# A change to a kernel

A Trainium2 kernel in Tile for eight cores. Each change is traced through the code before it is run; then its result is given, and at the end why.

## The inputs

From the reference program:

~~~python
D_MODEL = 2048
BATCH = 1
SEQ = 128
DEPTH = 2
DEC_BATCH = 1
DEC_SEQ = 256
PAST_LEN = 128
GRID_W = 64
HEAD_DIM = 64
ATTN_W = D_MODEL // 2
N_HEADS = ATTN_W // HEAD_DIM
N_KV_HEADS = 4
GQA_GROUP = N_HEADS // N_KV_HEADS
KV_W = N_KV_HEADS * HEAD_DIM
POOL_W = D_MODEL // 4
POOL_WINDOWS = (2, 4, 8, 16)
POOL_GROUPS = len(POOL_WINDOWS)
POOL_GW = POOL_W // POOL_GROUPS
CONV_W = D_MODEL // 4
CONV_K = 31
MIX_W = ATTN_W + POOL_W + CONV_W
IN_W = ATTN_W + 2 * KV_W + POOL_W + 2 * CONV_W
WINDOW = 128
BLOCK = 128
D_FF = 4 * D_MODEL
ROPE_BASE = 10000.0
EPS = 1e-6
NEG = -1e30
kernel_name = 'hybrid_pool_swa_conformer_flow_step'
_drawn_inputs = setup_float32
def setup_float32(seed: int = 0) -> dict:
    key = jax.random.key(0)
    ks = jax.random.split(key, 24)
    def nrm(k, shape, scale):
        return jax.random.normal(k, shape, jnp.float32) * scale
    return {
        'x_prompt': nrm(ks[0], (BATCH, SEQ, D_MODEL), 1.0),
        'x_sample': nrm(ks[1], (DEC_BATCH, DEC_SEQ, D_MODEL), 1.0),
        'cache_k': nrm(ks[2], (DEC_BATCH, DEPTH, PAST_LEN, N_KV_HEADS, HEAD_DIM), 1.0),
        'cache_v': nrm(ks[3], (DEC_BATCH, DEPTH, PAST_LEN, N_KV_HEADS, HEAD_DIM), 1.0),
        'c': nrm(ks[4], (DEC_BATCH, D_MODEL), 1.0),
        'c_ctx': nrm(ks[5], (D_MODEL,), 1.0),
        'w_ada': nrm(ks[6], (DEPTH, D_MODEL, 6 * D_MODEL), D_MODEL ** -0.5),
        'b_ada': nrm(ks[7], (DEPTH, 6 * D_MODEL), 0.02),
        'g_pre1': 1.0 + nrm(ks[8], (DEPTH, D_MODEL), 0.02),
        'g_post1': 1.0 + nrm(ks[9], (DEPTH, D_MODEL), 0.02),
        'g_pre2': 1.0 + nrm(ks[10], (DEPTH, D_MODEL), 0.02),
        'g_post2': 1.0 + nrm(ks[11], (DEPTH, D_MODEL), 0.02),
        'w_in': nrm(ks[12], (DEPTH, D_MODEL, IN_W), D_MODEL ** -0.5),
        'sink': nrm(ks[13], (DEPTH, N_HEADS), 0.5),
        'w_pool': nrm(ks[14], (DEPTH, POOL_GROUPS, POOL_GW, POOL_GW), POOL_GW ** -0.5),
        'pool_scale': 1.0 + nrm(ks[15], (DEPTH, POOL_W), 0.1),
        'conv_dw': nrm(ks[16], (DEPTH, CONV_K, CONV_W), CONV_K ** -0.5),
        'conv_b': nrm(ks[17], (DEPTH, CONV_W), 0.02),
        'conv_ln_g': 1.0 + nrm(ks[18], (DEPTH, CONV_W), 0.02),
        'conv_ln_b': nrm(ks[19], (DEPTH, CONV_W), 0.02),
        'w_conv_pw': nrm(ks[20], (DEPTH, CONV_W, CONV_W), CONV_W ** -0.5),
        'w_out': nrm(ks[21], (DEPTH, MIX_W, D_MODEL), MIX_W ** -0.5),
        'w_mlp1': nrm(ks[22], (DEPTH, D_MODEL, D_FF), D_MODEL ** -0.5),
        'w_mlp2': nrm(ks[23], (DEPTH, D_FF, D_MODEL), D_FF ** -0.5),
    }
def setup_float32(seed=0):
    import zlib
    import numpy as np
    out = dict(_drawn_inputs(seed))
    spreads = {}
    factors = {'g_pre1': 2.946,
     'g_post1': 4.326,
     'g_pre2': 4.622,
     'g_post2': 4.843,
     'sink': 64.0,
     'conv_b': 7.116,
     'conv_ln_g': 8.0,
     'conv_ln_b': 8.0,
     'cache_k': 8.0,
     'cache_v': 8.0}
    for name, (base, spread) in spreads.items():
        noise = np.random.default_rng([zlib.crc32(name.encode()), seed]).standard_normal(out[name].shape)
        drawn = base * np.exp(spread * noise) if base else spread * noise
        out[name] = __import__('jax').numpy.asarray(drawn.astype(out[name].dtype))
    for name, factor in factors.items():
        out[name] = (out[name] * factor).astype(out[name].dtype)
    return out
def setup_inputs():
    return {k: jnp.asarray(v).astype(jnp.bfloat16) for k, v in setup_float32(0).items()}
~~~

## The kernel

This version passes the check below.

~~~python
from contextlib import ExitStack
import ml_dtypes
import numpy as np
from concourse import mybir
import concourse.bass as bass
BF = mybir.dt.bfloat16
F16 = mybir.dt.float16
F32 = mybir.dt.float32
ALU = mybir.AluOpType
ACT = mybir.ActivationFunctionType
AX = mybir.AxisListType
G8 = [list(range(8))]
C8 = ("core_a", "core_b", "hbm")
C4 = ("core_a", "core_b")
D = 2048
EPS = 1e-6
INFLIGHT = 4
DMA_RATE = 310.0
EXP_S = 1500
EXP_B = 2500
LAT_S = 2600
LAT_AG = 4800
LAT_A2A = 4800
NADA = 5
def input_shard_spec():
    return {
        "cache_k": (None, None, None, C4, None),
        "cache_v": (None, None, None, C4, None),
        "sink": (None, C8),
        "conv_dw": (None, None, C8),
        "conv_b": (None, C8),
        "conv_ln_g": (None, C8),
        "conv_ln_b": (None, C8),
        "w_mlp1": (None, None, C8),
        "w_mlp2": (None, C8, None),
    }
def _pool_matrix(n, w):
    m = np.zeros((n, n), np.float64)
    for t in range(n):
        lo, hi = max(t - w // 2, 0), min(t - w // 2 + w, n)
        m[lo:hi, t] = 1.0 / (hi - lo)
        m[t, t] -= 1.0
    return m
def _tables():
    pool = np.zeros((4, 128, 5, 128), np.float32)
    for g in range(4):
        w = 2 << g
        pool[g, :, 0, :] = _pool_matrix(128, w)
        mb = _pool_matrix(256, w)
        pool[g, :, 1:3, :] = mb[0:128].reshape(128, 2, 128)
        pool[g, :, 3:5, :] = mb[128:256].reshape(128, 2, 128)
    inv = 10000.0 ** (-np.arange(16) / 16.0)
    n = np.arange(256)
    d = np.arange(64)
    pos = np.where(d[:, None] < 32, (n // 64)[None, :], (n % 64)[None, :])
    ang = pos * inv[d % 16][:, None]
    cos = np.cos(ang)
    sin = np.sin(ang) * np.where((d % 32) < 16, -1.0, 1.0)[:, None]
    rq = np.stack([np.concatenate([cos, cos]), np.concatenate([sin, sin])], 1).astype(np.float32)
    rk = np.stack([cos.T.reshape(2, 128, 64), sin.T.reshape(2, 128, 64)], 0)
    rk = rk.transpose(2, 0, 1, 3).astype(np.float32).copy()
    return pool, rq, rk
def kernel(tc, ins, outs):
    nc = tc.nc
    pool_np, rq_np, rk_np = _tables()
    qi = np.arange(128)
    c_np = np.zeros((128, 1088), np.float32)
    c_np[:, 0:128] = np.eye(128)
    c_np[qi, 128 + (qi ^ 16)] = 1.0
    c_np[:, 256:320] = np.tile(np.eye(64), (2, 1))
    c_np[:, 320:448] = np.where(qi[None, :] <= qi[:, None], 0.0, -1e30)
    c_np[:, 448:576] = np.where(qi[:, None] <= qi[None, :], 0.0, -1e30)
    c_np[0:16:2, 576:704] = 1.0
    c_np[1:16:2, 704:832] = 1.0
    c_np[0:64, 832] = 1.0
    c_np[0:64, 961] = 1.0
    pool_dr = nc.inline_tensor(pool_np.reshape(4 * 128, 640).astype(np.float16), name="pool_tab")
    rope_np = np.concatenate([rq_np.reshape(128, 512), rk_np.reshape(128, 256)], 1)
    rope_dr = nc.inline_tensor(rope_np.astype(np.float16), name="rope_tab")
    c_dr = nc.inline_tensor(c_np.astype(ml_dtypes.bfloat16), name="const_tab")
    pid = nc.sync.partition_id()
    half = pid // 2
    pidp = nc.gpsimd.partition_id()
    with ExitStack() as es:
        cp = es.enter_context(tc.sbuf_pool(name="const", bufs=1))
        wp = es.enter_context(tc.sbuf_pool(name="wts", bufs=1))
        ap_ = es.enter_context(tc.sbuf_pool(name="act", bufs=1))
        pp = es.enter_context(tc.psum_pool(name="ps", bufs=1))
        es.enter_context(tc.manual_schedule(engines={mybir.EngineType.PE, mybir.EngineType.SP}))
        def st(shape, dt, name, bufs=1, pool=None, tag=None):
            return (pool or ap_).tile(shape, dt, name=name, tag=tag or name, bufs=bufs)
        def pbig(name="pb"):
            return pp.tile([128, 512], F32, name=name, tag="big", bufs=5)
        def pmisc(name="pm", dt=F32):
            return pp.tile([128, 512 if dt == F32 else 1024], dt, name=name, tag="misc", bufs=3)
        clk = {"pe": 0.0, "dma": 6000.0}
        events = {}
        hist = []
        def wdma(out, in_, f=1.0):
            i = nc.sync.dma_start(out=out, in_=in_).ins
            if len(hist) >= INFLIGHT:
                tc.add_manual_dep(
                    i, hist[-INFLIGHT], mybir.DependencyInfo(mybir.DependencyClass.Sync, mybir.DependencyReason.DATA), reason="pace"
                )
            hist.append(i.name)
            n = 2
            for d in out.shape:
                n *= d
            clk["dma"] = max(clk["dma"], clk["pe"]) + f * n / DMA_RATE
            return clk["dma"] + 2500.0
        def coll(out, in_, stream, exp=None, **kw):
            with tc.collective(replica_groups=G8, shared_outs=[out], sems=1, stream=stream) as cc:
                (recv,) = cc.sems
                inc = cc.remote_dma_broadcast_einops(out, in_, remote_sem=recv, **kw)
                cc.wait_inc(recv, inc, acquire=[out], expected_ns=exp)
        def run(tasks):
            live = [[p, 0.0, g, None] for p, g in tasks]
            while live:
                best = None
                for t in live:
                    if t[3] is not None:
                        if t[3] not in events:
                            continue
                        t[1] = max(t[1], events[t[3]])
                        t[3] = None
                    if t[1] <= clk["pe"] and (best is None or t[0] < best[0]):
                        best = t
                if best is None:
                    cand = [t[1] for t in live if t[3] is None]
                    assert cand, [t[3] for t in live]
                    clk["pe"] = max(clk["pe"] + 1.0, min(cand))
                    continue
                try:
                    y = next(best[2])
                except StopIteration:
                    live.remove(best)
                    continue
                if y[0] == "ev":
                    best[3] = y[1]
                else:
                    clk["pe"] += y[0]
                    best[1] = clk["pe"] + y[1]
        def done(name, lat=0.0):
            events[name] = clk["pe"] + lat
        nc.scalar.add_instruction(
            mybir.InstLoadActFuncSet(name=nc.get_next_instruction_name(), act_func_set_id=6, engine=mybir.EngineType.Activation, ins=[], outs=[])
        )
        epst = st([128, 1], F32, "epst", pool=cp)
        nc.vector.memset(epst[:], EPS)
        ones32 = st([128, 128], F32, "ones32", pool=cp)
        nc.vector.memset(ones32[:], 1.0)
        cvr = st([128, 2, 16], BF, "cvr", pool=cp)
        nc.scalar.dma_start(out=cvr[:, 0, :], in_=ins["c_ctx"][:].rearrange("(p k) -> p k", p=128))
        nc.scalar.dma_start(out=cvr[:, 1, :], in_=ins["c"][0].rearrange("(p k) -> p k", p=128))
        xr = st([48, D], BF, "xr", pool=wp, tag="w2", bufs=4)
        cb = st([128, 1088], BF, "cb", pool=cp)
        nc.scalar.dma_start(out=cb[:], in_=c_dr[:, :])
        nc.gpsimd.dma_start(out=xr[0:16, :], in_=ins["x_prompt"][0][bass.ds(pidp * 16, 16), :])
        for i in range(2):
            nc.gpsimd.dma_start(out=xr[16 + 16 * i : 32 + 16 * i, :], in_=ins["x_sample"][0][bass.ds(pidp * 16 + 128 * i, 16), :])
        vec = st([12, 256], BF, "vec", pool=cp)
        for l in range(2):
            nc.gpsimd.dma_start(
                out=vec[6 * l : 6 * l + 6, :],
                in_=ins["b_ada"][l].rearrange("(j n) -> j n", j=6)[:, bass.ds(pidp * 256, 256)],
            )
        gv = st([128, 128], BF, "gv", pool=cp)
        for i, nm in enumerate(("g_pre1", "g_post1", "g_pre2", "g_post2")):
            nc.gpsimd.dma_start(out=gv[32 * i : 32 * i + 32, :], in_=ins[nm].rearrange("l (k p) -> (l k) p", p=128))
        idb = cb[:, 0:128]
        mask = cb[:, 320:576].rearrange("p (a b) -> p a b", a=2)
        one2 = cb[0:64, 832:1088].rearrange("p (a b) -> p a b", a=2)
        idh = st([128, 128], F16, "idh", pool=cp)
        nc.vector.tensor_copy(idh[:], cb[:, 0:128])
        cth = st([128, 2, 16], F32, "cth", pool=cp)
        nc.vector.tensor_scalar(cth[:], cvr[:], -40.0, None, op0=ALU.max)
        nc.scalar.activation(cth[:], cth[:], ACT.Exp, scale=-1.0)
        nc.scalar.activation(cth[:], cth[:], ACT.Ln, bias=1.0)
        nc.scalar.activation(cth[:], cth[:], ACT.Exp, scale=-1.0)
        scT = st([128, 16, 2], F16, "scT", pool=cp)
        nc.vector.tensor_tensor(scT[:].rearrange("p k v -> p v k"), cth[:], cvr[:], op=ALU.mult)
        xT = {}
        xps = pmisc("xps", BF)
        for k in range(16):
            nc.tensor.transpose(xps[:, k * 48 : (k + 1) * 48], xr[0:48, k * 128 : (k + 1) * 128], idb[0:48, 0:48])
        xv = xps[:, 0:768].rearrange("p (k c n) -> p c k n", k=16, c=3)
        for c in range(3):
            xT[c] = st([128, 16, 16], F32, f"x{c}", bufs=2)
            nc.vector.tensor_copy(xT[c][:], xv[:, c, :, :])
        vecT = st([128, 2, 12], F32, "vecT", pool=cp)
        gT = st([128, 4, 2, 16], F32, "gT", pool=cp)
        def vectors():
            vps = pmisc("vps", BF)
            for c in range(2):
                nc.tensor.transpose(vps[:, c * 32 : c * 32 + 12], vec[0:12, c * 128 : (c + 1) * 128], cb[0:12, 0:12])
            nc.tensor.transpose(vps[:, 64:192], gv[:], idb)
            nc.vector.tensor_copy(vecT[:], vps[:, 0:64].rearrange("p (c v) -> p c v", c=2)[:, :, 0:12])
            nc.vector.tensor_copy(gT[:].rearrange("p a b c -> p (a b c)"), vps[:, 64:192])
        W = {}
        mods = {}
        def load_ada(l, j):
            tt, ev = [], 0
            for q in range(2):
                t = st([128, 8, 256], BF, "ada", bufs=NADA, pool=wp)
                tt.append(t)
                for u in range(2):
                    src = ins["w_ada"][l].rearrange("(p k) n -> p k n", p=128)
                    ev = wdma(t[:, 4 * u : 4 * u + 4, :], src[:, 8 * q + 4 * u : 8 * q + 4 * u + 4, bass.ds(pid * 256 + j * 2048, 256)])
            W["ada", l, j] = tt
            events["ada", l, j] = ev
        def load_win(l):
            wq = st([128, 16, 128], BF, "wq", bufs=1, pool=wp)
            wag = st([128, 16, 128], BF, "wag", bufs=1, pool=wp)
            wkvp = st([128, 16, 192], BF, "wkvp", bufs=1, pool=wp)
            src = ins["w_in"][l].rearrange("(k p) n -> p k n", p=128)
            for t, o, n, off, key in (
                (wag, 0, 64, pid * 64 + 2048, None),
                (wag, 64, 64, pid * 64 + 2560, "wag"),
                (wkvp, 0, 64, half * 64 + 1024, None),
                (wkvp, 64, 64, half * 64 + 1280, None),
                (wkvp, 128, 64, pid * 64 + 1536, "wkvp"),
                (wq, 0, 128, pid * 128, "wq"),
            ):
                np_ = n // 32
                for q in range(np_):
                    ks = slice(q * 16 // np_, (q + 1) * 16 // np_)
                    ev = wdma(t[:, ks, o : o + n], src[:, ks, bass.ds(off, n)], 2.0)
                if key:
                    events[key, l] = ev
            W["win", l] = (wq, wag, wkvp)
        def load_wout(l):
            wpl = st([128, 4, 128], BF, "wpl", pool=wp)
            wpw = st([128, 4, 512], BF, "wpw", pool=wp, tag="ada", bufs=NADA)
            wraw = st([128, 8, 256], BF, "wraw", pool=wp, tag="ada", bufs=NADA)
            psc = st([128, 4], BF, "psc", pool=wp)
            nc.scalar.dma_start(out=psc[:], in_=ins["pool_scale"][l].rearrange("(g p) -> p g", p=128))
            wdma(wpl[:], ins["w_pool"][l].rearrange("g c d -> c g d"))
            wdma(wpw[:], ins["w_conv_pw"][l].rearrange("(k p) n -> p k n", p=128))
            events["wfold", l] = wdma(wraw[:], ins["w_out"][l].rearrange("(k p) n -> p k n", p=128)[:, 8:16, bass.ds(pid * 256, 256)])
            W["wout", l] = [wpl, wpw, wraw, psc]
        def load_wat(l):
            wat = st([128, D], BF, "wat", pool=wp)
            for q in range(2):
                events["wat", l] = wdma(wat[:, q * 1024 : (q + 1) * 1024], ins["w_out"][l][bass.ds(pid * 128, 128), q * 1024 : (q + 1) * 1024])
            W["wat", l] = wat
        def load_w1(l, i):
            t = st([128, 16, 256], BF, "w1", bufs=4, pool=wp)
            for q in range(4):
                ev = wdma(t[:, 4 * q : 4 * q + 4, :], ins["w_mlp1"][l, 512 * q : 512 * (q + 1), i * 256 : (i + 1) * 256].rearrange("(k p) n -> p k n", p=128))
            W["w1", l, i] = t
            events["w1", l, i] = ev
        def load_w2(l, i):
            t = st([128, 8, 512], BF, "w2", bufs=4, pool=wp)
            for q in range(4):
                ev = wdma(t[:, 2 * q : 2 * q + 2, :], ins["w_mlp2"][l, 256 * q : 256 * (q + 1), i * 512 : (i + 1) * 512].rearrange("(k p) n -> p k n", p=128))
            W["w2", l, i] = t
            events["w2", l, i] = ev
        dwr = st([16, 2, 128], BF, "dwr", pool=cp)
        nc.vector.memset(dwr[:], 0.0)
        cvv = st([6, 64], BF, "cvv", pool=cp)
        skb = st([128, 4], BF, "skb", pool=cp)
        rope = st([128, 768], F16, "rope", pool=cp)
        ptab = st([128, 5, 128], F16, "ptab", pool=cp)
        ckr = st([128, 2, 2, 64], BF, "ckr", pool=cp)
        cvt = st([128, 2, 64], BF, "cvt", pool=cp)
        dwT = st([128, 32], F32, "dwT", pool=cp)
        cvT = st([64, 6], F32, "cvT", pool=cp)
        skc = st([128, 4], BF, "skc", pool=cp)
        perm = st([128, 128], F16, "perm", pool=cp)
        sel = st([16, 2, 128], F32, "sel", pool=cp)
        ckT = st([128, 2, 128], BF, "ckT", pool=cp)
        dg = [st([128, 16, 64], F16, f"dg{l}", pool=cp) for l in range(2)]
        rq = rope[:, 0:512].rearrange("p (a b) -> p a b", a=2)
        rk = rope[:, 512:768].rearrange("p (a b c) -> p a b c", a=2, b=2)
        def tables():
            nc.gpsimd.dma_start(out=rope[:], in_=rope_dr[:, :])
            for l in range(2):
                nc.gpsimd.dma_start(out=dwr[0:15, l, :], in_=ins["conv_dw"][l, 0:30, :].rearrange("(t u) c -> t (u c)", u=2))
            nc.gpsimd.dma_start(out=dwr[15:16, :, 0:64], in_=ins["conv_dw"][:, 30:31, :].rearrange("l o c -> o l c"))
            for i, nm in enumerate(("conv_b", "conv_ln_g", "conv_ln_b")):
                nc.gpsimd.dma_start(out=cvv[2 * i : 2 * i + 2, :], in_=ins[nm][:, :])
            nc.gpsimd.dma_start(out=skb[:], in_=ins["sink"][:, :].rearrange("l h -> (l h)").unsqueeze(0).to_broadcast([128, 4]))
            for u in range(2):
                nc.gpsimd.dma_start(out=ckr[:, :, u, :], in_=ins["cache_k"][0, :, :, 0, :].rearrange("l p d -> p l d"))
            nc.gpsimd.dma_start(out=cvt[:], in_=ins["cache_v"][0, :, :, 0, :].rearrange("l p d -> p l d"))
        def consts():
            yield ("ev", ("adad", 0, 1))
            cps = pmisc("cps", BF)
            for l in range(2):
                nc.tensor.transpose(cps[:, l * 16 : (l + 1) * 16], dwr[0:16, l, :], cb[0:16, 0:16])
            nc.tensor.transpose(cps[0:64, 32:38], cvv[0:6, :], cb[0:6, 0:6])
            nc.vector.tensor_copy(dwT[:], cps[:, 0:32])
            nc.vector.tensor_copy(cvT[:], cps[0:64, 32:38])
            for l in range(2):
                nc.vector.tensor_tensor(
                    dg[l][:],
                    cb[:, 256:320].unsqueeze(1).to_broadcast([128, 16, 64]),
                    dwT[:, l * 16 : (l + 1) * 16].unsqueeze(2).to_broadcast([128, 16, 64]),
                    op=ALU.mult,
                )
            nc.vector.tensor_scalar(skc[:], skb[:], 8.0, None, op0=ALU.mult)
            nc.vector.tensor_copy(perm[:], cb[:, 128:256])
            nc.vector.tensor_copy(sel[:], cb[0:16, 576:832].rearrange("p (a b) -> p a b", a=2))
            tp = pmisc("cktp", BF)
            for l in range(2):
                nc.tensor.transpose(tp[:, l * 128 : (l + 1) * 128], ckr[:, l, :, :].rearrange("p a b -> p (a b)"), idb)
            nc.vector.tensor_copy(ckT[:].rearrange("p a b -> p (a b)"), tp[:, 0:256])
            yield (300, 0)
        def ada(l, chunks):
            nj = len(chunks)
            m = st([128, nj, 2, 2], F32, f"mod{l}_{chunks[0]}", pool=cp)
            for i, j in enumerate(chunks):
                yield ("ev", ("ada", l, j))
                tt = W["ada", l, j]
                ps = pmisc("adaps")
                for c in range(2):
                    for k in range(16):
                        nc.tensor.matmul(ps[:, 2 * c : 2 * c + 2], lhsT=tt[k // 8][:, k % 8, c * 128 : (c + 1) * 128], rhs=scT[:, k, :], start=k == 0, stop=k == 15)
                if (l, j) == (0, 0):
                    vectors()
                nc.vector.tensor_tensor(
                    m[:, i, :, :],
                    ps[:, 0:4].rearrange("p (c v) -> p c v", c=2),
                    vecT[:, :, 6 * l + j : 6 * l + j + 1].to_broadcast([128, 2, 2]),
                    op=ALU.add,
                )
                events["adad", l, j] = clk["pe"] + 900
                yield (860, 0)
            mg = st([128, 8, nj, 2, 2], F32, f"mg{l}_{chunks[0]}", pool=cp)
            coll(mg[:], m[:], "w", EXP_S, repeat="R p j c v -> S p R j c v")
            for i, j in enumerate(chunks):
                o = st([128, 2, 16], F32, f"mo{l}_{j}", pool=cp)
                src = mg[:, :, i, :, :]
                dst = o[:].rearrange("p v (r c) -> p r c v", c=2)
                gi = {1: 0, 2: 1, 4: 2, 5: 3}.get(j)
                if gi is None:
                    nc.vector.tensor_copy(dst, src)
                else:
                    for v in range(2):
                        g = gT[:, gi, l, :].rearrange("p (r c) -> p r c", c=2)
                        if j in (1, 4):
                            nc.vector.scalar_tensor_tensor(dst[:, :, :, v], src[:, :, :, v], 1.0, g, op0=ALU.add, op1=ALU.mult)
                        else:
                            nc.vector.tensor_tensor(dst[:, :, :, v], src[:, :, :, v], g, op=ALU.mult)
                mods[l, j] = o
                done(("mod", l, j), 3500)
            yield (0, 0)
        def fold(l):
            yield ("ev", ("wfold", l))
            wpl, wpw, wraw, psc = W["wout", l]
            psc32 = st([128, 4], F32, "psc32", pool=wp)
            nc.vector.tensor_copy(psc32[:], psc[:])
            wplT = st([128, 4, 128], BF, "wplT", pool=wp)
            tp = pmisc("tp1", BF)
            for g in range(4):
                nc.tensor.transpose(tp[:, g * 128 : (g + 1) * 128], wpl[:, g, :], idb)
            for g in range(4):
                nc.vector.tensor_scalar(wplT[:, g, :], tp[:, g * 128 : (g + 1) * 128], psc32[:, g : g + 1], None, op0=ALU.mult)
            yield (300, 0)
            wpwT = st([128, 4, 512], BF, "wpwT", pool=wp, tag="ada", bufs=NADA)
            for kd in range(4):
                tp = pmisc("tp2", BF)
                for kc in range(4):
                    nc.tensor.transpose(tp[:, kc * 128 : (kc + 1) * 128], wpw[:, kc, kd * 128 : (kd + 1) * 128], idb)
                nc.scalar.copy(wpwT[:, kd, :], tp[:, 0:512])
                yield (300, 300)
            yield (0, 700)
            wpc = st([128, 8, 256], BF, "wpc", pool=wp)
            for R in range(8):
                ps = pmisc("fold")
                g, hh = R // 2, R % 2
                nc.tensor.matmul(ps[0:64, 0:256], lhsT=wplT[:, g, hh * 64 : hh * 64 + 64], rhs=wraw[:, g, :], start=True, stop=True)
                for kd in range(4):
                    nc.tensor.matmul(ps[64:128, 0:256], lhsT=wpwT[:, kd, R * 64 : R * 64 + 64], rhs=wraw[:, 4 + kd, :], start=kd == 0, stop=kd == 3)
                nc.scalar.copy(wpc[:, R, :], ps[:, 0:256])
                yield (750, 200)
            done(("wpwt", l))
            wpr = st([128, 8, 256], BF, "wpr", bufs=1, pool=wp)
            coll(wpr[:], wpc[:], "w", EXP_B, rearrange="R p S n -> S p R n")
            W["wo", l] = wpr[:].rearrange("p r n -> p (r n)")
            done(("wo", l), 5000)
            yield (0, 0)
        def stat1(c, src):
            sq = st([128, 16, 16], F32, f"sq{c}", bufs=1)
            nc.scalar.activation(sq[:].rearrange("p n k -> p k n"), src, ACT.Square)
            red = st([128, 16], F32, f"red{c}", bufs=2)
            nc.vector.tensor_reduce(red[:], sq[:], axis=AX.X, op=ALU.add)
            return red
        def stat2(c, red):
            ps = pmisc("rs")
            nc.tensor.matmul(ps[:, 0:16], lhsT=ones32[:], rhs=red[:], start=True, stop=True)
            r = st([128, 16], F32, f"r{c}", bufs=2)
            nc.scalar.activation(r[:], ps[:, 0:16], ACT.Ln, bias=epst[:], scale=1.0 / D)
            nc.scalar.activation(r[:], r[:], ACT.Exp, scale=-0.5)
            return r[:].unsqueeze(1).to_broadcast([128, 16, 16])
        def mod(l, j, c):
            return mods[l, j][:, 0 if c == 0 else 1, :].unsqueeze(2).to_broadcast([128, 16, 16])
        def prenorm(l, j, c):
            x = xT[c]
            red = stat1(c, x[:])
            yield (0, 1000)
            r = stat2(c, red)
            yield (150, 0)
            yield ("ev", ("mod", l, j + 1))
            xa = st([128, 16, 16], F32, f"xa{c}", tag=f"fg{c}", bufs=1)
            nc.vector.tensor_tensor(xa[:], x[:], mod(l, j + 1, c), op=ALU.mult)
            nc.vector.tensor_tensor(xa[:], xa[:], r, op=ALU.mult)
            h = st([128, 256], F16, f"h{c}", bufs=1)
            nc.vector.tensor_tensor(h[:].rearrange("p (k n) -> p k n", k=16), xa[:], mod(l, j, c), op=ALU.add)
            hT = st([128, 8, 256], F16, f"hT{c}", tag=f"buf{c}", bufs=1)
            coll(hT[:], h[:], c, EXP_B, repeat="R p f -> S p R f")
            W["hT", l, j, c] = hT[:].rearrange("p r (k n) -> p r k n", k=16)
            done(("hT", l, j, c), LAT_AG)
        def post(l, j, c, fs, dt=F32):
            fr = st([128, 8, 256], BF, f"fr{c}", bufs=1)
            coll(fr[:], fs[:], c, EXP_B, rearrange="R p S f -> S p R f")
            yield (0, LAT_A2A)
            ps = pmisc("fsum")
            for R in range(8):
                nc.tensor.matmul(ps[:, 0:256], lhsT=idb, rhs=fr[:, R, :], start=R == 0, stop=R == 7)
            pv = ps[:, 0:256].rearrange("p (k n) -> p k n", k=16)
            fg = st([128, 16, 16], F32, f"fg{c}", bufs=1)
            red = stat1(c, pv)
            nc.vector.tensor_tensor(fg[:], pv, mod(l, j, c), op=ALU.mult)
            yield (1050, 1100)
            r = stat2(c, red)
            nc.vector.tensor_tensor(fg[:], fg[:], r, op=ALU.mult)
            x2 = st([128, 16, 16], dt, f"x{c}" if dt == F32 else f"xo{c}", tag=f"x{c}" if dt == F32 else f"sq{c}", bufs=2 if dt == F32 else 1)
            nc.vector.tensor_tensor(x2[:], fg[:], xT[c][:], op=ALU.add)
            xT[c] = x2
            yield (150, 1400)
        def chain(l, j, c, key, nxt):
            yield ("ev", key)
            yield ("ev", ("mod", l, j))
            fs = W[key]
            yield from post(l, j, c, fs, F32 if nxt else BF)
            if nxt:
                yield from prenorm(nxt[0], nxt[1], c)
            else:
                yield from output(c)
        def evac(c, fs, ps, q):
            dst = fs[:].rearrange("p s (k n) -> p k s n", k=16)[:, 4 * q : 4 * q + 4, :, :]
            src = ps[:, 0:512].rearrange("p (k s n) -> p k s n", k=4, s=8)
            if q % 2:
                nc.vector.tensor_copy(dst, src)
            else:
                nc.scalar.copy(dst, src)
        def rn(ap):
            return ap.rearrange("p (r n) -> p r n", r=8)
        TL = {}
        def mm(l, c):
            yield ("ev", ("hT", l, 0, c))
            yield ("ev", ("wag", l))
            if c == 2:
                yield ("ev", ("mm", l, 1))
            wq, wag, wkvp = W["win", l]
            hT = W["hT", l, 0, c]
            t = 0 if c == 0 else c - 1
            if c == 0:
                a = pbig("mmA")
                ag, qp, zr = a[:, 0:128], a[:, 128:256], a[:, 256:448]
                TL[l, "A"] = (ag, zr, qp)
            else:
                if c == 1:
                    TL[l, "Bt"] = (pbig("aqB"), pbig("zrB"))
                aq, zr = TL[l, "Bt"]
                ag, qp, zr = aq[:, t * 128 : t * 128 + 128], aq[:, 256 + t * 128 : 384 + t * 128], zr[:, t * 192 : t * 192 + 192]
                TL[l, "B"] = (aq[:, 0:256], TL[l, "Bt"][1][:, 0:384], aq[:, 256:512])
            hc = st([128, 16, 128], F16, f"hc{c}", tag="hc", bufs=1)
            nc.vector.tensor_copy(hc[:].rearrange("p k (r n) -> p k r n", r=8), hT.rearrange("p r k n -> p k r n"))
            for k in range(16):
                nc.tensor.matmul(rn(ag), lhsT=wag[:, k, :], rhs=hT[:, :, k, :], start=k == 0, stop=k == 15)
                if k % 8 == 7:
                    yield (530, 0)
            done(("ag", l, c), 100)
            yield ("ev", ("wkvp", l))
            for k in range(16):
                nc.tensor.matmul(zr, lhsT=hc[:, k, :], rhs=wkvp[:, k, :], start=k == 0, stop=k == 15)
                if k % 8 == 7:
                    yield (790, 0)
            done(("zr", l, c), 100)
            yield ("ev", ("wq", l))
            for k in range(16):
                nc.tensor.matmul(rn(qp), lhsT=wq[:, k, :], rhs=hT[:, :, k, :], start=k == 0, stop=k == 15)
                if k % 8 == 7:
                    yield (530, 0)
            done(("mm", l, c), 100)
            if c == 2:
                done(("winfree", l))
        MIX = {}
        def sigm(e):
            nc.scalar.activation(e, e, ACT.Exp, scale=-1.0)
            nc.scalar.activation(e, e, ACT.Ln, bias=1.0)
            nc.scalar.activation(e, e, ACT.Exp, scale=-1.0)
        def conv(l, s):
            c = 0 if s == "A" else 2
            N = 128 if s == "A" else 256
            yield ("ev", ("ag", l, c))
            agp = TL[l, s][0]
            mix = MIX[l, s] = st([128, 2, N], F16, f"mix{s}", bufs=1)
            th = st([64, N], F32, f"th{s}", tag=f"tmp{s}", bufs=4)
            nc.vector.tensor_scalar(th[:], agp[64:128, :], -40.0, None, op0=ALU.max)
            sigm(th[:])
            hp = st([128, N + 32], F16, f"hp{s}", bufs=1)
            nc.gpsimd.memset(hp[:], 0.0)
            nc.vector.tensor_tensor(hp[0:64, 15 : 15 + N], th[:], agp[0:64, :], op=ALU.mult)
            nc.vector.tensor_tensor(hp[64:128, 14 : 14 + N], th[:], agp[0:64, :], op=ALU.mult)
            yield (0, 1900 if N == 128 else 2400)
            cpp = pbig("cpp")
            for t in range(16):
                nc.tensor.matmul(cpp[0:64, 0:N], lhsT=dg[l][:, t, :], rhs=hp[:, 2 * t : 2 * t + N], start=t == 0, stop=t == 15)
            ch = st([64, N], F32, f"ch{s}")
            nc.scalar.activation(ch[:], cpp[0:64, 0:N], ACT.Identity, bias=cvT[:, l : l + 1])
            chq = st([64, 2, N], BF, f"chq{s}")
            nc.vector.tensor_copy(chq[:, 0, :], ch[:])
            nc.vector.tensor_tensor(chq[:, 1, :], ch[:], ch[:], op=ALU.mult)
            yield (1060 if N == 128 else 2110, 1000)
            csp = pmisc("csp")
            for u in range(2):
                nc.tensor.matmul(csp[:, 0:N], lhsT=one2[:, u, :], rhs=chq[:, u, :], start=u == 0, stop=u == 1)
            cs = st([2, N], F32, f"cs{s}")
            nc.scalar.copy(cs[:], csp[0:2, 0:N])
            cr = st([16, N], F32, f"cr{s}")
            coll(cr[:], cs[:], "c" + s, EXP_S, repeat="R p f -> S (R p) f")
            yield (200, LAT_S)
            mp = pmisc("mp")
            nc.tensor.matmul(mp[:, 0:N], lhsT=sel[:, 0, :], rhs=cr[:], start=True, stop=True)
            nc.tensor.matmul(mp[:, 256 : 256 + N], lhsT=sel[:, 1, :], rhs=cr[:], start=True, stop=True)
            mu = st([64, N], F32, f"mu{s}", tag=f"tmp{s}", bufs=4)
            nc.vector.tensor_scalar(mu[:], mp[0:64, 0:N], 1.0 / 512, None, op0=ALU.mult)
            m2 = st([64, N], F32, f"m2{s}", tag=f"tmp{s}", bufs=4)
            nc.vector.tensor_tensor(m2[:], mu[:], mu[:], op=ALU.mult)
            va = st([64, N], F32, f"va{s}", tag=f"tmp{s}", bufs=4)
            nc.vector.scalar_tensor_tensor(va[:], mp[0:64, 256 : 256 + N], 1.0 / 512, m2[:], op0=ALU.mult, op1=ALU.subtract)
            nc.vector.tensor_scalar(va[:], va[:], 0.0, None, op0=ALU.max)
            nc.scalar.activation(va[:], va[:], ACT.Ln, bias=epst[0:64, :])
            nc.scalar.activation(va[:], va[:], ACT.Exp, scale=-0.5)
            nc.vector.tensor_tensor(ch[:], ch[:], mu[:], op=ALU.subtract)
            nc.vector.tensor_tensor(ch[:], ch[:], va[:], op=ALU.mult)
            nc.vector.tensor_scalar(ch[:], ch[:], cvT[:, 2 + l : 3 + l], cvT[:, 4 + l : 5 + l], op0=ALU.mult, op1=ALU.add)
            th2 = st([64, N], F32, f"th{s}", tag=f"tmp{s}", bufs=4)
            nc.vector.tensor_scalar(th2[:], ch[:], -40.0, None, op0=ALU.max)
            sigm(th2[:])
            nc.vector.tensor_tensor(mix[64:128, 1, :], th2[:], ch[:], op=ALU.mult)
            done(("conv", l, s), 3000 if N == 128 else 4500)
            yield (450 if N == 128 else 900, 0)
        def attn(l, s):
            c = 0 if s == "A" else 2
            N = 128 if s == "A" else 256
            T = N // 128
            yield ("ev", ("zr", l, c))
            agp, zr, qp = TL[l, s]
            zv = zr.rearrange("p (t f) -> p t f", t=T)
            vpl = st([128, T, 128], F16, f"vpl{s}", bufs=1)
            nc.scalar.copy(vpl[:], zv[:, :, 64:192])
            kr = st([128, T, 2, 64], F16, f"kr{s}", bufs=1)
            if s == "A":
                ko = st([128, 128], BF, "ko", bufs=1)
                nc.vector.tensor_copy(ko[:], zr[:, 0:128])
                for u in range(2):
                    nc.vector.tensor_copy(kr[:, :, u, :], zv[:, :, 0:64])
            else:
                t1 = st([128, T, 64], F32, "t1")
                t2 = st([128, T, 64], F32, "t2")
                nc.vector.tensor_tensor(t1[:], zv[:, :, 0:64], rk[:, 0, :, :], op=ALU.mult)
                z4 = zv[:, :, 0:64].rearrange("p t (a h i) -> p t a h i", a=2, h=2)
                s4 = rk[:, 1, :, :].rearrange("p t (a h i) -> p t a h i", a=2, h=2)
                o4 = t2[:].rearrange("p t (a h i) -> p t a h i", a=2, h=2)
                for hh in range(2):
                    nc.vector.tensor_tensor(o4[:, :, :, hh, :], z4[:, :, :, 1 - hh, :], s4[:, :, :, hh, :], op=ALU.mult)
                for u in range(2):
                    nc.vector.tensor_tensor(kr[:, :, u, :], t1[:], t2[:], op=ALU.add)
            yield ("ev", ("mm", l, c))
            qT = st([128, N], F16, f"qT{s}", bufs=1)
            if s == "A":
                nc.scalar.copy(qT[:], qp)
            else:
                q0 = st([128, N], F16, "q0")
                nc.scalar.copy(q0[:], qp)
            yield (0, 500)
            ktp = pmisc("ktp", F16)
            for t in range(T):
                nc.tensor.transpose(ktp[:, t * 128 : (t + 1) * 128], kr[:, t, :, :].rearrange("p a b -> p (a b)"), idh[:])
            kT = st([128, N], F16, f"kT{s}", bufs=1)
            nc.vector.tensor_copy(kT[:], ktp[:, 0:N])
            if s == "B":
                sw = pmisc("sw")
                nc.tensor.matmul(sw[:, 0:N], lhsT=perm[:], rhs=q0[:], start=True, stop=True)
                q1 = st([128, N], F32, "q1")
                q2 = st([128, N], F32, "q2")
                nc.vector.tensor_tensor(q1[:], qp, rq[:, 0, :], op=ALU.mult)
                nc.vector.tensor_tensor(q2[:], sw[:, 0:N], rq[:, 1, :], op=ALU.mult)
                nc.vector.tensor_tensor(qT[:], q1[:], q2[:], op=ALU.add)
            yield (300, 200 if s == "A" else 1300)
            NK = 128 if s == "A" else 384
            nt = 2 * T
            mx = st([128, nt], F32, f"mx{s}", bufs=2)
            sm = st([128, nt], F32, f"sm{s}", bufs=2)
            units = [(h, b) for b in range(T) for h in range(2)]
            ps_, pt_ = {}, {}
            def scores(h, b):
                i = h * T + b
                sl = slice(h * 64, h * 64 + 64)
                qs = qT[sl, b * 128 : (b + 1) * 128]
                sc = pbig("sc")
                if s == "A":
                    nc.tensor.matmul(sc[:, 0:128], lhsT=qs, rhs=kT[sl, 0:128], start=True, stop=True)
                else:
                    o = 1 - b
                    nc.tensor.matmul(sc[:, b * 128 : (b + 1) * 128], lhsT=qs, rhs=kT[sl, b * 128 : (b + 1) * 128], start=True, stop=True)
                    nc.tensor.matmul(sc[:, 256:384], lhsT=qs, rhs=ckT[sl, l, :], start=True, stop=True)
                    nc.tensor.matmul(sc[:, o * 128 : (o + 1) * 128], lhsT=qs, rhs=kT[sl, o * 128 : (o + 1) * 128], start=True, stop=False)
                    nc.tensor.matmul(sc[:, o * 128 : (o + 1) * 128], lhsT=idb, rhs=mask[:, b, :], start=False, stop=True)
                nc.tensor.matmul(sc[:, NK : NK + 1], lhsT=idb, rhs=skc[:, 2 * l + h : 2 * l + h + 1], start=True, stop=True)
                nc.vector.tensor_reduce(mx[:, i : i + 1], sc[:, 0 : NK + 1], axis=AX.X, op=ALU.max)
                nc.vector.tensor_scalar(mx[:, i : i + 1], mx[:, i : i + 1], -0.125, None, op0=ALU.mult)
                p = st([128, NK + 1], F16, f"p{s}", bufs=2)
                nc.scalar.activation(p[:], sc[:, 0 : NK + 1], ACT.Exp, bias=mx[:, i : i + 1], scale=0.125, accum_out=sm[:, i : i + 1])
                nc.vector.reciprocal(sm[:, i : i + 1], sm[:, i : i + 1])
                nc.vector.tensor_scalar(p[:, 0:NK], p[:, 0:NK], sm[:, i : i + 1], None, op0=ALU.mult)
                ps_[h, b] = p
            def trans(h, b):
                p = ps_[h, b]
                ptp = pmisc("ptp", F16)
                for j in range(NK // 128):
                    nc.tensor.transpose(ptp[:, j * 128 : (j + 1) * 128], p[:, j * 128 : (j + 1) * 128], idh[:])
                pT = st([128, NK], F16, f"pT{s}", bufs=2)
                nc.vector.tensor_copy(pT[:], ptp[:, 0:NK])
                pt_[h, b] = pT
            U = 200 if s == "A" else 550
            L = 1500 if s == "A" else 2300
            nj = NK // 128
            scores(*units[0])
            yield (U, 0)
            scores(*units[1])
            yield (U, 0)
            plp = pmisc("plp")
            for o in range(T):
                for t in range(T):
                    mt = ptab[:, 0, :] if T == 1 else ptab[:, 1 + 2 * t + o, :]
                    nc.tensor.matmul(plp[0:64, o * 128 : (o + 1) * 128], lhsT=vpl[:, t, 64:128], rhs=mt, start=t == 0, stop=t == T - 1)
            yield ("ev", ("ag", l, c))
            mix = MIX[l, s]
            nc.scalar.copy(mix[0:64, 1, :], plp[0:64, 0:N])
            yield (300, L - 500)
            op_ = pbig("op_")
            for n, (h, b) in enumerate(units):
                trans(h, b)
                if n + 2 < len(units):
                    scores(*units[n + 2])
                    yield (300 + U, 400)
                else:
                    yield (nj * 90, 500)
                sl = slice(h * 64, h * 64 + 64)
                for j in range(nj):
                    vv = cvt[:, l, :] if j == 2 else vpl[:, j, 0:64]
                    nc.tensor.matmul(op_[sl, b * 128 : (b + 1) * 128], lhsT=vv, rhs=pt_[h, b][:, j * 128 : (j + 1) * 128], start=j == 0, stop=j == nj - 1)
                yield (nj * 66, 1000 if n + 1 < len(units) and s == "B" else 0)
                if s == "A" and n == 0:
                    pass
                if h == 1:
                    nc.scalar.copy(mix[:, 0, b * 128 : (b + 1) * 128], op_[:, b * 128 : (b + 1) * 128])
            done(("attn", l, s), 500)
            if s == "A":
                kg = st([128, 8, 128], BF, "kg", bufs=1)
                coll(kg[:], ko[:], "kv", EXP_S, repeat="R p f -> S p R f")
                for u in range(2):
                    nc.gpsimd.dma_start(
                        out=outs[2 + u][0, l],
                        in_=kg[:].rearrange("p (j e) f -> p j e f", e=2)[:, :, 0, u * 64 : (u + 1) * 64],
                    )
            yield (0, 0)
        def outproj(l, c):
            s = "A" if c == 0 else "B"
            yield ("ev", ("conv", l, s))
            yield ("ev", ("attn", l, s))
            yield ("ev", ("wo", l))
            yield ("ev", ("wat", l))
            wat, wpr = W["wat", l], W["wo", l]
            mix = MIX[l, s]
            t = 0 if c == 0 else c - 1
            fs = st([128, 8, 256], BF, f"fs{c}", tag=f"buf{c}", bufs=1)
            for q in range(4):
                ps = pbig("mixps")
                for i in range(4):
                    m = 4 * q + i
                    for k in range(2):
                        w = (wat, wpr)[k]
                        nc.tensor.matmul(ps[:, i * 128 : (i + 1) * 128], lhsT=w[:, m * 128 : (m + 1) * 128], rhs=mix[:, k, t * 128 : (t + 1) * 128], start=k == 0, stop=k == 1)
                evac(c, fs, ps, q)
                yield (530, 0)
            W["fs1", l, c] = fs
            done(("fs1", l, c), 600)
        def mlp(l, c):
            yield ("ev", ("hT", l, 3, c))
            hT = W["hT", l, 3, c]
            hid = st([128, 8, 128], BF, f"hid{c}", tag="hid", bufs=2)
            for g in range(4):
                yield ("ev", ("w1", l, g))
                ps = pbig("m1")
                for i in range(2):
                    for k in range(16):
                        nc.tensor.matmul(rn(ps[:, i * 128 : (i + 1) * 128]), lhsT=W["w1", l, g][:, k, i * 128 : (i + 1) * 128], rhs=hT[:, :, k, :], start=k == 0, stop=k == 15)
                        if k % 8 == 7 and not (i == 1 and k == 15):
                            yield (530, 0)
                rl = st([128, 256], F32, "rl", bufs=2)
                nc.scalar.activation(rl[:], ps[:, 0:256], ACT.Relu)
                nc.vector.tensor_tensor(hid[:, 2 * g : 2 * g + 2, :].rearrange("p a n -> p (a n)"), rl[:], rl[:], op=ALU.mult)
                yield (530, 0)
            if c == 2:
                done(("w1free", l))
            done(("m1", l, c), 0)
            yield (0, 700)
            fs = st([128, 8, 256], BF, f"fs{c}", tag=f"buf{c}", bufs=1)
            for q in range(4):
                yield ("ev", ("w2", l, q))
                ps = pbig("m2")
                for i in range(4):
                    for k in range(8):
                        nc.tensor.matmul(ps[:, i * 128 : (i + 1) * 128], lhsT=W["w2", l, q][:, k, i * 128 : (i + 1) * 128], rhs=hid[:, k, :], start=k == 0, stop=k == 7)
                    if i < 3:
                        yield (530, 0)
                evac(c, fs, ps, q)
                yield (530, 0)
                if c == 2:
                    done(("w2free", l, q))
            W["fs2", l, c] = fs
            done(("fs2", l, c), 600)
        def output(c):
            xo = st([16, D], BF, f"xrow{c}", tag=f"buf{c}", bufs=1)
            for q in range(2):
                tp = pmisc("otp", BF)
                for k in range(8):
                    nc.tensor.transpose(tp[0:16, k * 128 : (k + 1) * 128], xT[c][:, 8 * q + k, :], idb)
                if q:
                    nc.vector.tensor_copy(xo[:, 1024:2048], tp[0:16, :])
                else:
                    nc.scalar.copy(xo[:, 0:1024], tp[0:16, :])
            xg = st([128, D], BF, f"xg{c}", tag=f"fr{c}", bufs=1)
            coll(xg[:], xo[:], c, EXP_B, repeat="R p f -> S (R p) f")
            dst = [outs[0][0], outs[1][0][0:128, :], outs[1][0][128:256, :]][c]
            nc.sync.dma_start(out=dst, in_=xg[:])
            yield (500, 0)
        def loads():
            for j in (0, 1):
                load_ada(0, j)
            yield ("ev", ("adad", 0, 0))
            yield ("ev", ("adad", 0, 1))
            load_wout(0)
            load_win(0)
            nc.sync.dma_start(out=ptab[:], in_=pool_dr[bass.ds(half * 128, 128), :].rearrange("p (a b) -> p a b", a=5))
            load_wat(0)
            load_w1(0, 0)
            yield ("ev", ("wpwt", 0))
            load_ada(0, 2)
            load_w1(0, 1)
            load_ada(0, 3)
            yield ("ev", ("adad", 0, 2))
            load_ada(0, 4)
            for i in range(2, 4):
                load_w1(0, i)
            for i in range(4):
                load_w2(0, i)
            yield ("ev", ("adad", 0, 4))
            load_ada(0, 5)
            yield ("ev", ("winfree", 0))
            load_win(1)
            for j in range(6):
                yield ("ev", ("adad", 0, 5) if j < 2 else ("adad", 1, j - 2))
                load_ada(1, j)
            yield ("ev", ("adad", 1, 5))
            yield ("ev", ("fs1", 0, 2))
            load_wout(1)
            load_wat(1)
            yield ("ev", ("w1free", 0))
            for i in range(4):
                load_w1(1, i)
            for i in range(4):
                yield ("ev", ("w2free", 0, i))
                load_w2(1, i)
        def hold(key, g):
            yield ("ev", key)
            yield from g
        def mark(l):
            events["start", l] = clk["pe"]
            yield (0, 0)
        tables()
        tasks = [(-1, loads()), (0.5, consts())]
        for j in ([0, 1], [2], [3, 4], [5]):
            tasks.append((3, ada(0, j)))
        for j in ([0, 1], [2, 3, 4], [5]):
            tasks.append((3, ada(1, j)))
        tasks += [(0.2, fold(0)), (6.5, fold(1))]
        for c in range(3):
            tasks.append((0, prenorm(0, 0, c)))
        for l in range(2):
            start = [(5, mm(0, 0)), (1, conv(0, "A")), (1, attn(0, "A"))] if l == 0 else [
                (5, hold(("m1", 0, 2), mm(1, 0))), (1, conv(1, "A")), (1, attn(1, "A"))]
            tasks += start
            tasks += [(5.1, hold(("fs2", 0, 2), mm(l, 1)) if l else mm(l, 1)), (5.2, mm(l, 2)), (1, conv(l, "B")), (1, attn(l, "B"))]
            for c in range(3):
                tasks.append((2, outproj(l, c)))
                tasks.append((0, chain(l, 2, c, ("fs1", l, c), (l, 3))))
                tasks.append((6 + c, mlp(l, c)))
                tasks.append((0, chain(l, 5, c, ("fs2", l, c), (1, 0) if l == 0 else None)))
        run(tasks)
~~~

## The check

Each version is built for the chip and then run in the instruction-level simulator with its race detector on. The run must end, and the outputs must be finite and agree with the reference within bounds. A version can fail by a data race, a semaphore race, a deadlock, NaN or inf, wrong values, a read of memory that it has not written, or a refusal by the build. The simulator fills memory that was never written with NaN and refuses most reads of bytes that still belong to an earlier tile. Tile gives a tile its slot at its first write; tiles of one tag take their slots in the order in which the code first writes them, while other ready work may be reordered; a deadlock over slots is found when the kernel is built. The race detector takes semaphore waits and drains, with what follows from them, as order. Queue order serves between TensorE's matmuls and transposes, except in the row-tile case below; on another engine it does not order a compute instruction's write after an earlier compute instruction's read, whatever the distance. It also counts as data races, when nothing orders them, two engines on one PSUM bank and 32-partition quadrant, reads included; two matmuls from different row tiles of one tiling mode into one bank and quadrant; and two Pool instructions in which different Q7 cores both read or both write the same 16 partitions, the cores being counted from each operand's start partition. A wait on an engine's compute instruction covers its earlier compute instructions. Most reads of SBUF or PSUM bytes last written under another tensor's name are refused, padding included.

## Change 1, to the kernel above

~~~diff
--- before.py
+++ after.py
@@ -86,7 +86,7 @@
         wp = es.enter_context(tc.sbuf_pool(name="wts", bufs=1))
         ap_ = es.enter_context(tc.sbuf_pool(name="act", bufs=1))
         pp = es.enter_context(tc.psum_pool(name="ps", bufs=1))
-        es.enter_context(tc.manual_schedule(engines={mybir.EngineType.PE, mybir.EngineType.SP}))
+        es.enter_context(tc.manual_schedule(engines={mybir.EngineType.PE, mybir.EngineType.SP, mybir.EngineType.DVE}))
         def st(shape, dt, name, bufs=1, pool=None, tag=None):
             return (pool or ap_).tile(shape, dt, name=name, tag=tag or name, bufs=bufs)
         def pbig(name="pb"):
~~~

### Trace

1. The diff has one hunk with one line. `manual_schedule(engines={PE, SP})` becomes `{PE, SP, DVE}`. No tile, tag, bank, shape or operand changes. What changes is that every `nc.vector` instruction now keeps the order in which the code emits it, instead of being picked when ready.

2. Operand legality: no instruction is new, so dtypes, memories and partition starts are as before. Space is unchanged too. Engine pairs on PSUM banks still get their waits from dependency tracking, so no new race follows from order alone.

3. Can a fixed DVE order form a cycle? By data alone, no: each instruction reads bytes written by earlier-emitted ones. Slots differ. When no slot of its tag is free, a tile's first write waits for the release of an older tile of its tag, and that release needs every accessor, some possibly emitted later. So the question is where a first write of a shared slot is emitted before the old tile's last reader.

4. Candidate: `hc = st([128, 16, 128], F16, f"hc{c}", tag="hc", bufs=1)`, first written by `nc.vector.tensor_copy(hc[:]...)` and read by the 16 `zr` matmuls after `yield ("ev", ("wkvp", l))`. Tasks `mm(0,0)` at priority 5 and `mm(0,1)` at 5.1 are both live from the start. Only c == 2 waits for `("mm", l, 1)`; c == 1 does not wait for c == 0. Can hc1's copy be emitted before hc0's zr matmuls? The event clock decides.

5. Let ta be the clock at which ada(0,1) is emitted.
   - adad(0,1) is ta+900, and the loads resume there.
   - load_wout takes 423+1691+1691 ≈ 3805, so `wfold` is about ta+7205.
   - Each load_win piece is 2·128·8·64 = 131072 bytes, times f=2, over 310 ≈ 845. wag has 4 pieces, giving an event near ta+10590. wkvp has 6 more, giving about ta+15660.
   - mods are done at ta+860+3500 = ta+4360. The three prenorms emit there, and hT events fall near ta+9160 for every c.

   So wag and all three hT are ready about 5 µs before wkvp.

6. Emission from there, in offsets from ta. Fold (0.2) starts at 7205 and reaches its R loop at about 10606.
   - 10590: mm(0,0) emits hc0's copy and half of ag, to 11120.
   - Fold R0 runs to 11870, ag's second half to 12400, fold R1 to 13150.
   - 13150: mm(0,0) marks ag done (event 13250) and waits for wkvp. mm(0,1) is the best ready task and emits hc1's copy on DVE.
   - Fold R2 runs to 14430. Conv(0,"A") (priority 1) then emits `th`, `sigm` and the two DVE multiplies into `hp`, yielding 1900, until about 16330.
   - mm(0,1) ag second half to 14960, fold R3 to 15710.
   - mm(0,0) emits zr k=0..7 to 16500, fold R4 to 17250.
   - Conv is now ready and emits the 16 `cpp` matmuls; zr k=8..15 of c=0 come after them.

7. Check for a cycle. DVE order: hc1 copy, then `th`, then the `hp` multiplies. PE order: `cpp`, then zr k=8..15. `cpp` reads `hp`, so it waits on DVE work behind hc1's copy. hc1's copy waits for hc0's only slot, which needs zr k=8..15. Those are behind `cpp` on PE, which is manual and in order. The chain closes. In the earlier version DVE could run `th` and `hp` while hc1's copy waited, so no cycle existed.

8. How sensitive is this to the estimates? If conv emitted its first part before hc1's copy, `chq` on DVE and `csp` on PE would still fall in the same region. Only an emission with all zr matmuls first escapes here.

9. A second place has the same form: `hid` has bufs=2 for three chunks, and its last readers wait on `("w2", l, q)`. mlp(0,2) may emit hid2's first DVE multiply before hid0's m2 matmuls, depending on w2 arrival. It is possible, not computed.

10. Other shared DVE tags: `tmpA` has th, mu, m2, va, th2 in one generator, each finished before its slot is reused. `p{s}` with bufs=2 has trans(n) emitted before scores(n+2). `buf{c}` and `fg{c}` pass through a single chunk's chain in order. These close.

11. The `hc` cycle is met first, in layer 0. The version is forecast to be refused with a deadlock over slots: DVE stuck at hc1's copy, PE at `cpp`. The remaining uncertainty is the exact interleaving in step 6.

Verdict before the run: it deadlocks (chance of passing: 8 in 100).

### Result

The version deadlocked.

~~~text
concourse.bass_interp.DeadlockException: Deadlock detected!
Tile hpA_2670 (needed by I-2671, InstMemset from kernel.py::505) is waiting for a slot of tag 'hpA' (without tag= or offset=, a tile's tag is its name) of pool 'act' (bufs=1); all of that tag's slots are held by hpA_504.
Tile hpB_3261 (needed by I-3262, InstMemset from kernel.py::505) is waiting for a slot of tag 'hpB' (without tag= or offset=, a tile's tag is its name) of pool 'act' (bufs=1); all of that tag's slots are held by hpB_857.
Tile ada_627 (needed by I-628, InstDMACopy from kernel.py::100) is waiting for a slot of tag 'ada' (without tag= or offset=, a tile's tag is its name) of pool 'wts' (bufs=5); all of that tag's slots are held by ada_613, ada_616, ada_624, wpwT_420, wraw_328.
Tile hc1_481 (needed by I-482, InstTensorCopy from kernel.py::470) is waiting for a slot of tag 'hc' of pool 'act' (bufs=1); all of that tag's slots are held by hc0_446.
If the tiles on a line above must be live at the same time, raise bufs= for their tag or give some of them another tag.
Core 0, ins I-500, InstTensorScalarPtr from kernel.py::502 deadlocked waiting for instruction I-482, InstTensorCopy from kernel.py::470 to start in instruction I-500
Core 0, ins I-501, InstActivation from kernel.py::492 deadlocked waiting for instruction I-500, InstTensorScalarPtr from kernel.py::502 to complete in instruction I-501
Core 0, ins I-502, InstActivation from kernel.py::493 deadlocked waiting for instruction I-501, InstActivation from kernel.py::492 to complete in instruction I-502
Core 0, ins I-503, InstActivation from kernel.py::494 deadlocked waiting for instruction I-502, InstActivation from kernel.py::493 to complete in instruction I-503
Core 0, ins I-506, InstTensorTensor from kernel.py::506 deadlocked waiting for instruction I-503, InstActivation from kernel.py::494 to complete in instruction I-506
[cut]
~~~

## Trying a fix

Steps 4 to 7 found this. The message has hc1_481 waiting for the slot held by hc0_446, and I-500 (`th`) behind I-482, hc1's copy. The copy must be emitted behind chunk 0's `zr` matmuls; one after the `wkvp` wait is, by task priority, without more space.

~~~diff
--- before.py
+++ after.py
@@ -467,6 +467,4 @@
                 ag, qp, zr = aq[:, t * 128 : t * 128 + 128], aq[:, 256 + t * 128 : 384 + t * 128], zr[:, t * 192 : t * 192 + 192]
                 TL[l, "B"] = (aq[:, 0:256], TL[l, "Bt"][1][:, 0:384], aq[:, 256:512])
-            hc = st([128, 16, 128], F16, f"hc{c}", tag="hc", bufs=1)
-            nc.vector.tensor_copy(hc[:].rearrange("p k (r n) -> p k r n", r=8), hT.rearrange("p r k n -> p k r n"))
             for k in range(16):
                 nc.tensor.matmul(rn(ag), lhsT=wag[:, k, :], rhs=hT[:, :, k, :], start=k == 0, stop=k == 15)
@@ -475,4 +473,6 @@
             done(("ag", l, c), 100)
             yield ("ev", ("wkvp", l))
+            hc = st([128, 16, 128], F16, f"hc{c}", tag="hc", bufs=1)
+            nc.vector.tensor_copy(hc[:].rearrange("p k (r n) -> p k r n", r=8), hT.rearrange("p r k n -> p k r n"))
             for k in range(16):
                 nc.tensor.matmul(zr, lhsT=hc[:, k, :], rhs=wkvp[:, k, :], start=k == 0, stop=k == 15)
~~~

Once `wkvp` is due, mm(0,0) at 5 stays ready until all 16 `zr` matmuls are emitted, so mm(0,1) at 5.1 copies afterwards; chunk 2 waits for chunk 1. PE order and space stay. For `hid`, the event clock puts mlp(0,0) near 66 µs and its last w2 near 73 µs, so hid0's matmuls should be emitted before hid2's first write. A slot cycle elsewhere on DVE is the remaining risk. Chance of passing: 84 in 100.

The patched version passed the check.

The pass confirms that the `hc` slot cycle is gone with DVE still in `manual_schedule`; the patched version was not run on a chip. The patch breaks the cycle itself; each copy is now emitted after its chunk's `ag` matmuls. "The copy must be emitted behind chunk 0's `zr` matmuls" is too strong: a second `hc` slot, if there were space for it, would remove that wait as well. `hid`, left unchanged, passes with the order that the event clock gives; other estimates could give another order.

## Why change 1 failed

The deciding rule, from code and message: on in-order engines a slot's last reader must not be queued behind work that depends on the slot's next first write or on anything queued after it. Before the change DVE was not held to emission order, so `th` and the `hp` multiplies could run ahead of the waiting copy, and `cpp` on PE could start.

On a chip. The build stops while the instructions are being ordered, so no program exists and nothing reaches a chip.

The trace in hindsight. Steps 4 to 7 decided it, and the ids bear out step 6 as far as `th`: after I-482, eight `ag` matmuls, the seven ids of fold R2 and the `mix` and `th` tiles make 17, so `th` is I-500. Step 8's last sentence is too strong: "Only an emission with all zr matmuls first escapes here." With `th` and `hp` ahead of hc1's copy, `cpp` may come before zr k=15, as long as `csp` comes after it. Step 9's `hid` doubt did not come true: the patched version leaves those lines as they were, and it passed. Step 10 found no cycle in its tags, and the pass agrees. The interleaving doubt of step 11 is settled for hc1 and `th`; the printed part of the message does not show `cpp` or the `zr` matmuls, whose order follows from the code and its event clock.

To carry over. When an engine is added to `manual_schedule`, check for each tag whether the old tile's last readers are emitted before the new first write. Where they are not, look for work emitted ahead of those readers on an in-order engine that needs that write or something behind it.
